# A change to a kernel

A Trainium2 kernel in raw Bass. Each change is traced through the code before it is run; then its result is given, and at the end why.

## The inputs

From the reference program:

~~~python
D_MODEL = 1024
BATCH = 1
SEQ = 256
DEPTH = 1
HEAD_DIM = 64
N_HEADS_MOBA = 8
N_HEADS_SB = 8
W_MOBA = N_HEADS_MOBA * HEAD_DIM
W_SB = N_HEADS_SB * HEAD_DIM
MOBA_BLOCK = 256
MOBA_TOPK = 3
Q_CHUNK = 128
PEER_HEADS = 8
PEER_NKEYS = 128
PEER_N_EXPERTS = PEER_NKEYS * PEER_NKEYS
PEER_QDIM = 256
PEER_HALF = PEER_QDIM // 2
PEER_TOPK = 16
PEER_TOK_CHUNK = 128
RMS_EPS = 1e-6
IN_SPLITS = [W_MOBA, W_MOBA, W_MOBA, W_SB, W_SB, W_SB, D_MODEL, D_MODEL]
IN_WIDTH = sum(IN_SPLITS)
DEPTH_2 = 2
GRID_W = 64
CTX_LEN = 256
N_MIXERS = 3
FFN_HIDDEN = -(-8 * D_MODEL // (3 * 256)) * 256
CONV_WIDTH = 3
MLA_HEADS = D_MODEL // 64
MLA_Q_LORA = 3 * D_MODEL // 4
MLA_KV_LORA = D_MODEL // 4
MLA_NOPE = 64
MLA_ROPE = 32
MLA_V = 64
DIFF_HEADS = 8
DIFF_HEAD_DIM = D_MODEL // (2 * DIFF_HEADS)
ROPE_THETA = 10000.0
NORM_EPS = 1e-6
Q_BLOCK = 128
_drawn_inputs = setup_inputs
def setup_inputs(seed=0):
    out = dict(first_inputs(seed))
    for name, value in second_inputs(seed + 1).items():
        if name != "x":
            out[name + "_2"] = value
    return out
def setup_inputs(seed=0):
    import zlib
    import numpy as np
    out = dict(_drawn_inputs(seed))
    spreads = {}
    factors = {'norm1_g': 3.566,
     'norm2_g': 2.682,
     'final_norm_g': 4.859,
     'ctx_2': 4.269,
     'norm_mix_g_2': 4.061,
     'norm_ffn_g_2': 19.633,
     'conv_b_2': 32.649,
     'mla_q_norm_g_2': 31.418,
     'mla_kv_norm_g_2': 42.054,
     'mla_qn_nope_g_2': 41.968,
     'mla_qn_rope_g_2': 64.0,
     'mla_kn_nope_g_2': 51.268,
     'mla_kn_rope_g_2': 52.587}
    for name, (base, spread) in spreads.items():
        noise = np.random.default_rng([zlib.crc32(name.encode()), seed]).standard_normal(out[name].shape)
        drawn = base * np.exp(spread * noise) if base else spread * noise
        out[name] = jnp.asarray(drawn.astype(out[name].dtype))
    for name, factor in factors.items():
        out[name] = (out[name] * factor).astype(out[name].dtype)
    return out
~~~

## The kernel

This version passes the check below. Parts that the changes do not touch are left out, as marked.

~~~python
from contextlib import ExitStack
import numpy as np
import concourse.bass as bass
from concourse import mybir
P = 128
T = 256
D = 1024
KD = D // P
HID = 2816
KH = HID // P
HEADS = 8
DH = 64
PH, KEYS, TOPK = 8, 128, 16
MH, NOPE, ROPE, MV = 16, 64, 32, 64
QH = NOPE + ROPE
QLAT, KVLAT = 768, 256
SLOTS = 4
SLOT = 2048
WIDE = SLOT // KD
BANKS = 4
# ... lines 21 to 28 left out
AX = mybir.AxisListType
def firsts(table):
    out, at = {}, 0
    for name, n in table:
        out[name] = at
        at += n
# ... lines 35 to 56 stand in the diff
        MATT.append(("value", (_s - 2) // 2))
    if _s - 1 < MH:
        MATT += [("turn", 2 * (_s - 1)), ("turn", 2 * (_s - 1) + 1)]
LOADED = ([("key", _n) for _n in range(8)] + [("value", _n) for _n in range(4)]
          + [("key", _n) for _n in range(8, 16)] + [("value", _n) for _n in range(4, 8)]
# ... lines 62 to 65 left out
for _n, _x in enumerate(LOADED):
    HEAD.append(_x)
    if _n >= 2 and (_n % 2 == 0 or _n >= 24):
        HEAD.append(_means.pop(0))
# ... lines 70 to 73 left out
PEER = []
for _s in range(8):
    PEER.append(("peer_q", _s))
    if _s >= 3 and _s % 2 == 1:
# ... lines 78 to 84 stand in the diff
          + layer0("lat", [("mixnorm_lat", 0, 1), ("conv_in_lat", 12, 12), ("mixnorm1_ctx", 0, 1)])
          + [("mixnorm1_lat", 0, 1), ("mla_in", 5, 6), ("qlat_norm", 0, 1),
             ("kvlat_norm", 0, 1), ("kpe_norm", 0, 1), ("kpe_turn", 0, 1), ("heads", 10, len(HEAD)),
             ("mla_attention", 0, len(MATT)), ("mla_out", 4, 4), ("ffnnorm1", 0, 1), ("up_1", 22, 22),
             ("down_1", 11, 4), ("turn_out", 0, 4)])
# ... lines 90 to 96 stand in the diff
RUN_OF = {"qkv": ("qkv", 0), "gates": ("qkv", 12), "peer_q": ("peer_q", 0), "conv_in_lat": ("conv_in_lat", 0), "up_lat": ("up_lat", 0), "down_lat": ("up_lat", 22),
          "up_1": ("up_1", 0), "down_1": ("up_1", 22)}
SPLIT_BEFORE = {}
_count = [0] * SLOTS
for _run, _n in RUNS:
    SPLIT_BEFORE[_run] = list(_count)
    for _j in range(_n):
        _count[(CHUNK[_run] + _j) % SLOTS] += 1
# ... lines 105 to 117 left out
CCOLS = firsts([("ident", 128), ("ones", 256), ("mean", 128), ("turn", 128), ("cos", T), ("sin", T),
                ("iota", 16), ("row", 2), ("eps", 1), ("end", 0),
                ("dist", 2 * T), ("strict", 2 * T), ("all", 0)])
def constants():
# ... lines 122 to 131 left out
    turn = np.zeros((QH, QH))
    for a in range(2):
        for j in range(half):
            lo = NOPE + a * axis + j
# ... lines 136 to 155 left out
def program(nc, w, consts_dram, out_dram):
    with ExitStack() as ctx:
        def sb(name, shape, dt=F32):
            return ctx.enter_context(nc.sbuf_tensor(name, shape, dt))
        def sem(name):
            return ctx.enter_context(nc.semaphore(name))
        bank = [ctx.enter_context(nc.psum_tensor(f"bank{b}", [P, 512], F32)) for b in range(BANKS)]
        wide = [ctx.enter_context(nc.psum_tensor(f"wide{b}", [P, 1024], F32)) for b in range(2)]
        sbank = [wide[b // 2][:, 512 * (b % 2):512 * (b % 2) + 512] for b in range(4)]
# ... lines 165 to 172 left out
        mod = sb("mod", [P, 2, 48, 2])
        gmod = sb("gmod", [P, 2, 2, KD, 2])
        h_lat = sb("h_lat", [P, KD, T])
        h_ctx = sb("h_ctx", [P, KD, T])
        nrm = sb("nrm", [P, KD, 2 * T])
        sq = sb("sq", [P, KD, T])
        std = sb("std", [P, 2, 2 * T])
        rstd = sb("rstd", [P, 2, 2 * T])
# ... lines 181 to 187 left out
        big = sb("big", [P, 10368])
        big_at = nc.sbuf_base - 4 * 10368
        more = sb("more", [P, 18432])
# ... lines 191 to 193 left out
        def view(a, at, *dims, dt=None):
            n = int(np.prod(dims))
            if dt is BF16:
                v = a[:, at:at + n // 2].bitcast(BF16)
            elif dt is not None:
                v = a[:, at:at + n].bitcast(dt)
            else:
                v = a[:, at:at + n]
            names = "abcd"[:len(dims)]
            return v.rearrange(f"p ({' '.join(names)}) -> p {' '.join(names)}",
                               **{x: d for x, d in zip(names, dims)})
# ... lines 205 to 217 stand in the diff
        vrows = view(more, 13568, P)
        brows = view(more, 13696, P)
        pq = view(big, 0, 16, T)
        keys_t = view(big, 4096, 16, P)
        keys = view(more, 14848, 16, P)
        x2_tok = view(big, 8320, 2, D)
        score = view(more, 14336, 2, 16, P)
# ... lines 225 to 234 left out
        cand = std[:, 1, 0:256]
        eq = std[:, 1, 256:512].rearrange("p (k m) -> p k m", k=TOPK)
        diags = ([rstd[:, 1, P * j:P * j + P] for j in range(4)] + [rstd[:, 0, T + P * j:T + P * j + P] for j in range(2)]
                 + [std[:, 0, T + P * j:T + P * j + P] for j in range(2)])
# ... lines 239 to 244 stand in the diff
        hid = view(big, 0, KH, T)
        w_hi = [over(f"high_weights{b}", [P, SLOT], more_at + 4 * SLOT * b) for b in range(SLOTS)]
        w_lo = [over(f"low_weights{b}", [P, SLOT], ring_at[b]) for b in range(SLOTS)]
        x_hi = over("high_input", [P, KD, T], more_at + 4 * 8192)
        x_lo = over("low_input", [P, KD, T], more_at + 4 * 10240)
        hid_lo = over("low_hidden", [P, KH, T], more_at + 4 * 12288)
        hid_hi = over("high_hidden", [P, KH, T], big_at)
        hid_raw = view(big, 5632, 2, 2, T)
# ... lines 253 to 265 left out
        ones = consts[:, CCOLS["ones"]:CCOLS["ones"] + 256]
        mean = consts[:, CCOLS["mean"]:CCOLS["mean"] + P]
        turn = consts[:, CCOLS["turn"]:CCOLS["turn"] + P]
# ... lines 269 to 280 left out
        s_context = sem("context_landed")
        s_masks = sem("masks_landed")
        s_keys = sem("keys_landed")
        w_landed = [sem(f"weights_landed{s}") for s in range(SLOTS)]
        w_free = [sem(f"weights_free{s}") for s in range(SLOTS)]
        full = [sem(f"bank_full{b}") for b in range(BANKS)]
# ... lines 287 to 294 left out
        s_soft_exp = sem("softmax_exp_done")
        s_arg = sem("stick_argument_ready")
        s_mod = sem("modulation_turned")
        m_landed = [sem(f"modulation_weights_landed{j}") for j in range(2)]
# ... lines 299 to 304 stand in the diff
        s_group = sem("peer_indices_ready")
        s_modded = sem("modulation_read")
        s_xtile = sem("peer_x_tile_ready")
# ... lines 308 to 319 left out
        w_split = [sem(f"split_weights{s}") for s in range(SLOTS)]
# ... lines 321 to 325 left out
        s_cvec = sem("conditioning_ready")
# ... lines 327 to 332 left out
        def steps(eng, first, count, size=4):
# ... lines 334 to 344 left out
        def bank_of(stage, s):
            return group(stage, s) % BANKS
        def wait_weights(eng, stage, s, i=0):
            c = CHUNK[stage] + s
            eng.wait_ge(w_landed[c % SLOTS], i * 16 + 16 * (c // SLOTS + 1))
        def wait_slot(eng, stage, s, i=0):
            c = CHUNK[stage] + s
            eng.wait_ge(w_free[c % SLOTS], i + (c // SLOTS + 1))
        def wait_full(eng, stage, s, i=0):
            g = group(stage, s)
            eng.wait_ge(full[g % BANKS], i + (g // BANKS + 1))
        def wait_free(eng, stage, s, i=0):
            g = group(stage, s)
            eng.wait_ge(free[g % BANKS], i + (g // BANKS + 1))
        def wait_emptied(eng, stage, s, i=0):
            g = group(stage, s)
            eng.wait_ge(free[g % BANKS], i + (g // BANKS + 2))
        def split_of(stage, s):
            run, off = RUN_OF[stage]
            n = off + s
            b = (CHUNK[run] + n) % SLOTS
            return run, n, b, SPLIT_BEFORE[run][b] + n // SLOTS + 1
        def wait_all_emptied(eng, stage, n):
            for s in range(max(0, n - BANKS), n):
                wait_emptied(eng, stage, s)
# ... lines 370 to 379 left out
        def _(sp):
            def load(stage, s, i, src, shape):
                wait_slot(sp, stage, s, i)
# ... lines 383 to 407 left out
            for b in range(SLOTS - 1):
                sp.sem_inc(w_free[b], 1)
            sp.dma_start(x_tok, w["x"][0].rearrange("(a p) d -> p a d", p=P)).then_inc(s_tokens, 16)
            sp.dma_start(consts[:, :], consts_dram[:, 0:CCOLS["end"]]).then_inc(s_tokens, 16)
# ... lines 412 to 414 left out
            def start(dst, src):
                sp.dma_start(dst, src).then_inc(s_vectors, 16)
# ... lines 417 to 429 left out
                start(vrows[r:r + 1, 0:NOPE], w[a])
                start(vrows[r:r + 1, NOPE:QH], w[b])
                start(vrows[r:r + 1, QH:P], w[b])
# ... lines 433 to 440 stand in the diff
            load_wide("gates", w["w_in"][0], 8, first=12 * WIDE)
            for stage, key in (("out_moba", "w_out_moba"), ("out_sb", "w_out_sb")):
                mv = w[key][0].rearrange("(k p) n -> p k n", p=P)
# ... lines 444 to 449 stand in the diff
            load_wide("mla_in", w["mla_w_in_2"][0], 4)
            mv = w["mla_w_in_2"][0].rearrange("(k p) n -> p k n", p=P)
            load("mla_in", 4, 0, mv[:, :, QLAT + KVLAT:QLAT + KVLAT + ROPE], (KD, ROPE))
# ... lines 453 to 460 left out
            wait_all_emptied(sp, "turn_out", 4)
            sp.dma_start(out_dram[0].rearrange("(a p) d -> p a d", p=P), out_tok).then_inc(s_out, 16)
            sp.wait_ge(s_out, 16)
        N_VECTORS = 16 * 18
        @block.gpsimd
        def _(pool):
# ... lines 467 to 491 left out
        def _(pe):
            def product(stage, rhs, kt, i, s, cols=WIDE, width=T, group=None):
# ... lines 494 to 504 left out
                mm.then_inc(full[bank_of(stage, g)], 1)
            def opens(stage, s, mm):
                mm.then_inc(w_free[(CHUNK[stage] + s - 1) % SLOTS], 1)
# ... lines 508 to 510 left out
            def turns(stage, g, pieces):
                wait_free(pe, stage, g)
                b = bank[bank_of(stage, g)]
                for col, src in pieces:
                    n, m = src.shape[0], src.shape[1]
                    mm = nc.tensor.transpose(b[0:m, col:col + n], src, ident[0:n, 0:n])
                mm.then_inc(full[bank_of(stage, g)], 1)
            def norm(r, stage, kt=KD, width=T, src=None):
# ... lines 519 to 524 left out
                mm.then_inc(full[bank_of(stage, 0)], 1)
# ... lines 526 to 530 left out
            def product_split(stage, i, s, n=None):
                _, _, slot, count = split_of(stage, s)
                pe.wait_ge(w_split[slot], i + count)
                wait_free(pe, stage, s, i)
                b = bank[bank_of(stage, s)]
                for m in range(2):
                    for k in range(KD):
                        if n is not None and m == 0:
                            pe.wait_ge(s_x_lo, KD * n + k + 1)
                        first, mm = three(
                            b[:, m * T:(m + 1) * T], x_hi[:, k, :], x_lo[:, k, :], slot,
                            lambda a: a.rearrange("p (k n) -> p k n", k=KD)[:, k, m * P:(m + 1) * P],
                            k == 0, k == KD - 1)
                        if m == k == 0:
                            opens(stage, s, first)
                mm.then_inc(full[bank_of(stage, s)], 1)
            def down_chunk_split(stage, j, s, i, first, last):
                _, _, slot, count = split_of(stage, s)
                pe.wait_ge(w_split[slot], i + count)
                for k in range(2):
                    for m in range(KD):
# ... lines 552 to 559 left out
                        if last and k == 1 and m % 2 == 1:
                            mm.then_inc(full[b], 1)
# ... lines 562 to 575 left out
            def down_chunk(stage, j, s, i, first, last):
                wait_weights(pe, stage, s, i)
                wt = ring[slot_of(stage, s)].rearrange("p (k n) -> p k n", k=2)
                for k in range(2):
                    for m in range(KD):
# ... lines 581 to 588 left out
                        if last and k == 1 and m % 2 == 1:
                            mm.then_inc(full[b], 1)
            def mod_chunk(j):
                pe.wait_ge(m_landed[j % 2], 16 * (j // 2 + 1))
                wait_free(pe, "mods", j)
                for k in range(KD):
                    rows = slice(32 * (k % 4), 32 * (k % 4) + 32)
                    mm = nc.tensor.matmul(bank[bank_of("mods", j)][rows, 0:WIDE], cvec[:, k, :], mod_w[j % 2][:, k, :],
                                          start=(k < 4), stop=(k >= 4))
                mm.then_inc(full[bank_of("mods", j)], 1)
            def mod_turn(j):
                wait_emptied(pe, "mods", j)
                for m in range(2):
                    mm = nc.tensor.matmul(sbank[3][:, 4 * j + 2 * m:4 * j + 2 * m + 2], mrow[:, j % 4, m * P:(m + 1) * P],
                                          sum4, start=True, stop=True)
                mm.then_inc(s_mod, 1)
            def lat(k):
                return nrm[:, k, T:2 * T]
            def con(k):
                return nrm[:, k, 0:T]
            def turn_tokens(stage, src):
                for g in range(4):
                    turns(stage, g, [(256 * a + 128 * t, src[:, t, (2 * g + a) * P:(2 * g + a + 1) * P])
                                     for a in range(2) for t in range(2)])
            pe.wait_ge(s_tokens, 32)
            turn_tokens("turn_x", x_tok)
            pe.wait_ge(s_vectors, N_VECTORS)
# ... lines 616 to 655 stand in the diff
                        mm = nc.tensor.matmul(sbank[b][:, t * T:(t + 1) * T],
# ... lines 657 to 690 stand in the diff
                    wait_weights(pe, stage, s)
                    for g in range(2 * s, 2 * s + 2):
                        wait_free(pe, stage, g)
                        for m in range(2):
                            col = (g % 2) * 256 + m * P
                            for k in range(4):
                                mm = nc.tensor.matmul(bank[bank_of(stage, g)][:, m * T:(m + 1) * T],
                                                      wt[:, k, col:col + P], o_t[:, 4 * n + k, :],
# ... lines 699 to 701 left out
                        mm.then_inc(full[bank_of(stage, g)], 1)
# ... lines 703 to 706 left out
            pe.wait_ge(s_keys, 16)
# ... lines 708 to 715 left out
            def peer_scores(g):
# ... lines 717 to 724 left out
                mm.then_inc(full[bank_of("peer_scores", g)], 1)
# ... lines 726 to 785 left out
            for m in range(2):
# ... lines 787 to 792 left out
                mm.then_inc(full[bank_of("mla_in", 3 + m)], 1)
# ... lines 794 to 801 left out
            mm.then_inc(full[bank_of("mla_in", 5)], 1)
# ... lines 803 to 808 left out
            nc.tensor.matmul(bank[bank_of("kpe_norm", 0)][NOPE:QH, :], mean[NOPE:QH, NOPE:QH],
                             square_wide(0)[NOPE:QH, :], start=True, stop=True)\
                .then_inc(full[bank_of("kpe_norm", 0)], 1)
            pe.wait_ge(s_norm, 12)
            wait_free(pe, "kpe_turn", 0)
            nc.tensor.matmul(bank[bank_of("kpe_turn", 0)][NOPE:QH, 0:T], turn[NOPE:QH, NOPE:QH],
                             kpe[NOPE:QH, T:2 * T], start=True, stop=True)\
                .then_inc(full[bank_of("kpe_turn", 0)], 1)
            for g, (kind, n) in enumerate(HEAD):
                if kind in ("key_mean", "query_mean"):
                    wait_emptied(pe, "heads", HEAD.index((kind.split("_")[0], n)))
# ... lines 820 to 857 left out
                mm.then_inc(full[bank_of("heads", g)], 1)
# ... lines 859 to 861 left out
            for s in range(MH + 2):
# ... lines 863 to 868 left out
                if s >= 2:
# ... lines 870 to 872 left out
                    for half in range(2):
                        wait_emptied(pe, "mla_attention", MATT.index(("turn", 2 * n + half)))
                    if n % 2 == 0:
                        wait_free(pe, "mla_attention", g)
                    lo = MV * (n % 2)
# ... lines 878 to 880 left out
                    if n % 2 == 1:
                        mm.then_inc(full[bank_of("mla_attention", g)], 1)
                if 1 <= s <= MH:
                    n = s - 1
                    pe.wait_ge(s_prob_v, HEADS + n + 1)
# ... lines 886 to 894 left out
            for g in range(4):
                turns("turn_out", g, [(P * a, h_lat[:, 4 * (g % 2) + a, (g // 2) * P:(g // 2) * P + P]) for a in range(4)])
        @block.scalar
# ... lines 898 to 903 stand in the diff
                src = bank[b][rows, cols]
                if len(dst.shape) == 3:
                    src = src.rearrange("p (a n) -> p a n", a=dst.shape[1])
                more_args = {} if bias is None else {"bias": bias}
                nc.scalar.activation(dst, src, func, scale=scale, **more_args).then_inc(free[b], 1)
            def leaves(stage, n, dst, per=2, **kw):
                for j, s, i in steps(act, 0, n):
                    where = bass.ds(j * per, per) if not isinstance(j, int) else slice(j * per, j * per + per)
                    leave(stage, s, dst[:, where, :], i, **kw)
# ... lines 913 to 915 left out
            def high(stage, s, i=0):
                run, n, b, _ = split_of(stage, s)
                wait_weights(act, run, n, i)
                nc.scalar.activation(w_hi[b][:, :], ring[b][:, :], ACT.Copy).then_inc(w_high[b], 1)
            def high_input(n, shift):
                for k in range(KD):
                    act.wait_ge(s_scaled, KD * n + k + 1)
                    if shift is None:
                        nc.scalar.activation(x_hi[:, k, :], nrm[:, k, T:2 * T], ACT.Copy).then_inc(s_x_hi, 1)
# ... lines 925 to 943 left out
            act.wait_ge(s_cvec, 1)
            for s, name in enumerate(("c", "c_ctx")):
                nc.scalar.activation(cvec[:, :, s], vec[:, VROWS[name]:VROWS[name] + 8], ACT.Silu).then_inc(s_cvec, 1)
            def load_mods(j):
                mv = w["mod_w_2"][j // MODS].rearrange("(k p) n -> p k n", p=P)
                nc.scalar.dma_start(mod_w[j % 2], mv[:, :, WIDE * (j % MODS):WIDE * (j % MODS) + WIDE])\
# ... lines 950 to 953 left out
            def mod_rows(j):
                if j >= 4:
                    act.wait_ge(s_mod, j - 3)
# ... lines 957 to 979 stand in the diff
                    if s < HEADS:
                        for t in range(2):
                            last = nc.scalar.activation(prob[:, s % 3, t, :], logit[:, s % 3, t, :], ACT.Exp,
                                                        bias=small[:, s, t:t + 1], accum_out=small[:, s, 2 + t:3 + t])
                        last.then_inc(s_soft_exp, 1)
# ... lines 985 to 1000 stand in the diff
                high("peer_q", s)
            root("norm2", D)
            high_input(1, None)
            for g in range(4):
                leave("turn_keys", g, keys_t[:, 4 * g:4 * g + 4, :])
            for g in range(2):
                leave("turn_x2", g, x2_tok[:, 1, 512 * g:512 * g + 512])
# ... lines 1008 to 1030 left out
            for quad in range(SLOTS_P // 4):
                act.wait_ge(s_dot, 4 * quad + 4)
                lo = 4 * (quad % 4)
                nc.scalar.activation(gelus[:, lo:lo + 4], dots[:, lo:lo + 4], ACT.Gelu).then_inc(s_gelu, 1)
                if quad == P // 4 - 1:
                    nc.scalar.activation(wide[0][:, :], x2_tok[:, 1, :], ACT.Copy).then_inc(s_xtile, 1)
# ... lines 1037 to 1044 left out
                if quad % (P // 4) == P // 4 - 1:
                    act.wait_ge(s_vdone, 4 * quad + 4)
                    nc.scalar.activation(x2_tok[:, 0, :], wide[1][:, :], ACT.Copy).then_inc(s_ptok, 1)
# ... lines 1048 to 1093 left out
            for s in range(MH + 2):
                if s < MH:
                    act.wait_ge(s_soft_in, HALVES + s + 1)
                    for t in range(2):
                        n = 2 * s + t
                        nc.scalar.activation(mprob[:, s % 2, t, :], sbank[n % 4], ACT.Exp, scale=QH ** -0.5,
                                             bias=msmall[:, s, t:t + 1], accum_out=msmall[:, s, 2 + t:3 + t])\
                            .then_inc(sc_free[n % 4], 1)
                if s >= 2 and s % 2 == 1:
                    leave("mla_attention", MATT.index(("value", (s - 2) // 2)), o_mla[:, (s - 2) // 2, :],
                          cols=slice(0, T))
# ... lines 1105 to 1116 left out
        def _(v):
            for b in range(4):
                v.sem_inc(sc_free[b], 1)
            v.sem_inc(s_hid, 2)
            nc.vector.memset(cvec[:, :, :], 0.0).then_inc(s_cvec, 1)
            counted = [0]
            def settle(instruction):
                counted[0] += 1
                instruction.then_inc(s_step, 1)
                v.wait_ge(s_step, counted[0])
# ... lines 1127 to 1130 left out
            def apply_norm(r, root_stage, kt, src, gain, dst, shift=None, width=T, rows=slice(0, P)):
                wait_emptied(v, root_stage, 0)
                settle(nc.vector.reciprocal(rstd[rows, 0, 0:width], std[rows, 0, 0:width]))
                for k in range(kt):
                    last = nc.vector.scalar_tensor_tensor(dst(k), src(k), gain(k), rstd[rows, 0, 0:width],
                                                          ALU.mult, ALU.mult)
                if shift is not None:
                    settle(last)
                    for k in range(kt):
                        last = nc.vector.tensor_scalar(dst(k), dst(k), shift(k), None, ALU.add)
                last.then_inc(s_norm, 1)
                v.wait_ge(s_norm, r + 1)
            def low(stage, s, i=0):
                _, _, b, count = split_of(stage, s)
                v.wait_ge(w_high[b], i + count)
                tt(w_lo[b][:, :], ring[b][:, :], w_hi[b][:, :].bitcast(F32), ALU.subtract)\
                    .then_inc(w_split[b], 1)
            def norm_split(n, stage, gain, shift=None):
# ... lines 1149 to 1152 left out
                if n == 0:
                    wait_emptied(v, "vectors", 0)
                    v.sem_inc(s_sq_free, 1)
                settle(nc.vector.reciprocal(rstd[:, 0, 0:T], std[:, 0, 0:T]))
                for k in range(KD + 1):
# ... lines 1158 to 1160 left out
                    if k >= 1:
# ... lines 1162 to 1164 left out
                        if shift is None:
                            last = tt(x_lo[:, m, :], lat(m), hi, ALU.subtract)
                        else:
                            last = nc.vector.scalar_tensor_tensor(x_lo[:, m, :], lat(m), shift(m), hi,
                                                                  ALU.add, ALU.subtract)
                        last.then_inc(s_x_lo, 1)
                v.wait_ge(s_x_lo, KD * (n + 1))
                v.sem_inc(s_norm, 1)
            def mod_norm_split(n, stage, layer, i):
                norm_split(n, stage, lambda k: gmod[:, layer, i, k, 0:1], lambda k: mod[:, layer, 24 * i + k, 0:1])
            def hidden_split(up, dn, n):
                for j, s, i in steps(v, 0, 11, 2):
# ... lines 1177 to 1182 left out
                    tt(raw, raw, bank[b][:, :].rearrange("p (a t) -> p a t", a=2), ALU.mult).then_inc(free[b], 1)
# ... lines 1184 to 1200 left out
            def residual_bank(stage, layer, i, h, who, g):
                wait_full(v, stage, g)
                b = bank_of(stage, g)
                for m in range(2):
                    k = 2 * g + m
                    last = nc.vector.scalar_tensor_tensor(
                        h[:, k, :], bank[b][:, m * T:(m + 1) * T], mod[:, layer, 24 * i + 16 + k, who:who + 1],
                        h[:, k, :], ALU.mult, ALU.add)
                last.then_inc(free[b], 1)
# ... lines 1210 to 1213 left out
            def hidden_pair(up, j, s, i):
# ... lines 1215 to 1217 left out
                here = some(hid, j * 2, 2)
                tt(here, here, bank[b][:, :].rearrange("p (a t) -> p a t", a=2), ALU.mult).then_inc(free[b], 1)
            def convolve(name, n):
# ... lines 1221 to 1224 left out
                for k in range(KD):
                    last = nc.vector.tensor_scalar(cproj[:, 8 + k, :], z[:, k, 0:T], vcol("conv_k", k),
                                                   vcol("conv_b", k), ALU.mult, ALU.add)
                settle(last)
                for tap in (1, 2):
                    for k in range(KD):
                        last = nc.vector.scalar_tensor_tensor(
                            cproj[:, 8 + k, :], z[:, k, tap:tap + T], vcol("conv_k", 8 * tap + k), cproj[:, 8 + k, :],
                            ALU.mult, ALU.add)
                    settle(last)
# ... lines 1235 to 1241 stand in the diff
                settle(tt(mod[:, layer], sbank[3][:, 96 * layer:96 * layer + 96].rearrange("p (m s) -> p m s", s=2),
                          spread_last(modb[:, 48 * layer:48 * layer + 48], 2), ALU.add))
                for i, name in enumerate(("mix", "ffn")):
                    a = VROWS[name] + 8 * layer
                    last = nc.vector.scalar_tensor_tensor(gmod[:, layer, i], mod[:, layer, 24 * i + 8:24 * i + 16, :],
                                                          1.0, spread_last(vec[:, a:a + 8], 2), ALU.add, ALU.mult)
                settle(last)
            v.wait_ge(s_masks, 16)
            def front(n):
# ... lines 1251 to 1260 left out
                else:
                    if n - 3 >= HEADS:
                        v.wait_ge(s_prob_s, n - 3 - HEADS + 1)
                    tt(logit[:, c], scores, strict, ALU.add).then_inc(sc_free[b], 1)
                    v.wait_ge(sc_free[b], n // 3 + 2)
                    nc.vector.scalar_tensor_tensor(expo[:, c], logit[:, c], -1.0, logit[:, c], ALU.mult, ALU.min)\
                        .then_inc(s_soft_in, 1)
            def back(n):
                c = n % 3
                v.wait_ge(s_soft_exp, n + 1)
                if n < HEADS:
# ... lines 1272 to 1280 stand in the diff
            for s in range(HALVES + 1):
                if s < HALVES:
# ... lines 1283 to 1290 stand in the diff
                    here = gate[:, 8 * n + 2 * g:8 * n + 2 * g + 2, :]
                    tt(here, here, bank[b][:, :].rearrange("p (a t) -> p a t", a=2), ALU.mult).then_inc(free[b], 1)
                wait_all_emptied(v, stage, 4)
            tt(gate[:, 0:8, :], gate[:, 0:8, :], gate[:, 8:16, :], ALU.add).then_inc(s_mixed, 1)
            modulation(0)
            modulation(1)
            v.sem_inc(s_modded, 1)
            tt(sq[:, :, :], h_ctx[:, :, :], h_ctx[:, :, :], ALU.mult).then_inc(s_sq, 1)
            for g in range(4):
                wait_full(v, "mix", g)
                b = bank_of("mix", g)
                here = h_lat[:, 2 * g:2 * g + 2, :]
                tt(here, here, bank[b][:, :].rearrange("p (a t) -> p a t", a=2), ALU.add).then_inc(free[b], 1)
            apply_norm(1, "mixnorm_ctx", KD, lambda k: h_ctx[:, k, :], lambda k: gmod[:, 0, 0, k, 1:2], con,
                       lambda k: mod[:, 0, k, 1:2])
            wait_all_emptied(v, "mix", 4)
# ... lines 1307 to 1309 left out
            def choose(g, at):
                rows = [score[:, g // PH, 2 * (g % PH) + b, :] for b in range(2)]
                if at == 0:
                    wait_emptied(v, "peer_scores", g // 2)
                    for b in range(2):
                        last = nc.vector.max(top[:, b, 0:8], rows[b])
                    settle(last)
                    for b in range(2):
                        nc.vector.max_index(top_i[:, b, 0:8], top[:, b, 0:8], rows[b])
                        last = nc.vector.match_replace(rows[b], top[:, b, 0:8], rows[b], -3.4e38)
                    settle(last)
                    for b in range(2):
                        last = nc.vector.max(top[:, b, 8:16], rows[b])
                    settle(last)
                    for b in range(2):
                        last = nc.vector.max_index(top_i[:, b, 8:16], top[:, b, 8:16], rows[b])
# ... lines 1326 to 1346 left out
            def pair(b):
# ... lines 1348 to 1356 left out
            def weigh(quad):
                v.wait_ge(s_gelu, quad + 1)
                lo = 4 * (quad % 4)
                tt(wts[:, lo:lo + 4], gelus[:, lo:lo + 4], gates_p[:, 4 * quad:4 * quad + 4], ALU.mult)\
                    .then_inc(s_wts, 1)
            def add_tile(t):
                v.wait_ge(s_pturn, t + 1)
                here = h_lat[:, :, P * t:P * t + P]
                tt(here, here, wide[1].rearrange("p (k n) -> p k n", k=KD), ALU.add).then_inc(s_padd, 1)
            def ctx_part(kind, s):
                if kind == "conv_in" and s == 11:
                    convolve("ctx", 12)
                if kind == "conv_out":
                    residual_bank("conv_out_ctx", 0, 0, h_ctx, 1, s)
                    if s == 3:
                        wait_all_emptied(v, "conv_out_ctx", 4)
                        tt(sq[:, :, :], h_ctx[:, :, :], h_ctx[:, :, :], ALU.mult).then_inc(s_sq, 1)
# ... lines 1374 to 1419 left out
            tt(sq[:, :, :], h_ctx[:, :, :], h_ctx[:, :, :], ALU.mult).then_inc(s_sq, 1)
# ... lines 1421 to 1434 left out
            for k in range(2):
                last = tt(square_wide(k, every), kvlat[:, k, :], kvlat[:, k, :], ALU.mult)
            last.then_inc(s_sq, 1)
# ... lines 1438 to 1445 left out
            nc.vector.tensor_tensor(std[rope, 0, 0:T], bank[b][rope, 0:T], sin[rope, :], ALU.mult).then_inc(free[b], 1)
            settle(tt(kpe[rope, T:2 * T], kpe[rope, T:2 * T], cos[rope, :], ALU.mult))
            tt(kpe[rope, T:2 * T], kpe[rope, T:2 * T], std[rope, 0, 0:T], ALU.add).then_inc(s_kpe, 1)
# ... lines 1449 to 1456 left out
            for s in range(9):
# ... lines 1458 to 1460 left out
                if s >= 1:
# ... lines 1462 to 1465 left out
                    pair = q[0:QH, 2 * n:2 * n + 2, :]
# ... lines 1467 to 1471 left out
            for s in range(MH + 1):
                if s < MH:
                    for t in range(2):
                        n = 2 * s + t
                        v.wait_ge(sc_full[n % 4], SCORED[n % 4] + n // 4 + 1)
                        last = nc.vector.tensor_reduce(msmall[:, s, 4 + t:5 + t], sbank[n % 4], AX.X, ALU.max, negate=True)
# ... lines 1478 to 1480 left out
                if s >= 1:
# ... lines 1482 to 1486 left out
                    for t in range(2):
                        last = nc.vector.tensor_scalar(mprob[:, m % 2, t, :], mprob[:, m % 2, t, :],
# ... lines 1489 to 1499 left out
def kernel(**inputs):
# ... lines 1501 to 1509 left out
    consts = nc.dram_tensor("in_consts_dram", arrays["in_consts_dram"].shape, F32, kind="ExternalInput").ap()
# ... lines 1511 to 1514 left out
~~~

## The check

Each version is built for the chip and then run in the instruction-level simulator with its race detector on. The run must end, and the outputs must be finite and agree with the reference within bounds. A version can fail by a data race, a semaphore race, a deadlock, NaN or inf, wrong values, a read of memory that it has not written, or a refusal by the build. The simulator fills memory that was never written with NaN and refuses most reads of bytes that still belong to an earlier tile. The race detector takes semaphore waits and drains, with what follows from them, as order. Queue order serves between TensorE's matmuls and transposes, except in the row-tile case below; on another engine it does not order a compute instruction's write after an earlier compute instruction's read, whatever the distance. It also counts as data races, when nothing orders them, two engines on one PSUM bank and 32-partition quadrant, reads included; two matmuls from different row tiles of one tiling mode into one bank and quadrant; and two Pool instructions in which different Q7 cores both read or both write the same 16 partitions, the cores being counted from each operand's start partition. A wait on an engine's compute instruction covers its earlier compute instructions. Most reads of SBUF or PSUM bytes last written under another tensor's name are refused, padding included.

## Change 1, to the kernel above

~~~diff
--- before.py
+++ after.py
@@ -35,22 +35,25 @@
     return out
 HALVES = 2 * HEADS
 MODS = 24
+FIRST = 6
+BEAT = dict(zip([0, 1, 2, 3, 4, 5, 6, 7, 8, 10, 11, 13, 14, 16], range(FIRST, 20)))
+MOD_LAG = 2
+def chunk_name(c):
+    return ("qkv", c) if c < 12 else ("gates", c - 12)
+def beat_mods(s):
+    return [j for j in (2 * (FIRST + s), 2 * (FIRST + s) + 1) if j < 2 * MODS]
 EARLY = []
-for _s in range(12):
-    EARLY += [("qkv", _s), ("mods", _s)]
-EARLY += [("turn_ctx", _g) for _g in range(4)]
-for _s in range(8):
-    EARLY += [("gates", _s), ("mods", 12 + _s)]
-MOD_STEP = [[] for _ in range(HALVES + 3)]
-for _j in range(20, 2 * MODS):
-    MOD_STEP[(_j - 20) * 17 // 28 + 1].append(_j)
-ATT = []
+for _s in range(FIRST):
+    EARLY += [("mods", 2 * _s), ("qkv", _s), ("mods", 2 * _s + 1)]
 for _s in range(HALVES + 3):
-    ATT += [("mod", _j) for _j in MOD_STEP[_s]]
+    EARLY += [("mods", _j) for _j in beat_mods(_s)[:1]]
+    if _s in BEAT:
+        EARLY.append(chunk_name(BEAT[_s]))
+    EARLY += [("mods", _j) for _j in beat_mods(_s)[1:]]
+    if _s == 4:
+        EARLY += [("turn_ctx", _g) for _g in range(4)]
     if 2 <= _s < HALVES + 2:
-        ATT.append(("turn", _s - 2))
-    if _s >= 3 and (_s - 3) % 2 == 1:
-        ATT.append(("value", (_s - 3) // 2))
+        EARLY.append(("turn", _s - 2))
 MATT = []
 for _s in range(1, MH + 2):
     if _s >= 2 and _s % 2 == 0:
@@ -78,7 +81,7 @@
         PEER.append(("peer_scores", _s // 2 - 1))
 PEER += [("peer_scores", _g) for _g in range(3, 8)]
 STAGES = ([("turn_x", 0, 4), ("vectors", 0, 2), ("norm1", 0, 1), ("early", 0, len(EARLY)), ("qkv", 12, 0),
-           ("gates", 8, 0), ("attention", 0, len(ATT)), ("out_moba", 2, 4), ("out_sb", 2, 4), ("mix", 4, 4),
+           ("gates", 8, 0), ("out_moba", 2, 4), ("out_sb", 2, 4), ("mix", 4, 4),
            ("mixnorm_ctx", 0, 1), ("norm2", 0, 1), ("turn_keys", 0, 4), ("turn_x2", 0, 2),
            ("peer", 0, len(PEER)), ("peer_q", 8, 0)]
           + layer0("ctx", [("conv_in_ctx", 12, 12)]) + [("norm_final", 0, 1)]
@@ -90,7 +93,6 @@
 CHUNK = firsts([(n, c) for n, c, _ in STAGES])
 GROUP = firsts([(n, g) for n, _, g in STAGES])
 PLACE = {x: GROUP["early"] + n for n, x in enumerate(EARLY)} | {x: GROUP["peer"] + n for n, x in enumerate(PEER)}
-PLACE |= {("mods", j): GROUP["attention"] + ATT.index(("mod", j)) for j in range(20, 2 * MODS)}
 def group(stage, s):
     return PLACE[stage, s] if (stage, s) in PLACE else GROUP[stage] + s
 RUNS = [("qkv", 20), ("peer_q", 8), ("conv_in_lat", 12), ("up_lat", 33), ("up_1", 33)]
@@ -205,13 +207,14 @@
         qk = view(big, 0, 16, T)
         gate = view(big, 4096, 16, T)
         vtok = view(big, 8192, 2, 1024)
-        logit = view(more, 0, 3, 2, T)
-        prob = view(more, 1536, 3, 2, T)
-        expo = view(more, 3072, 3, 2, T)
-        soft = view(more, 4608, 3, 2, T)
-        prob_t = view(more, 6144, 2, 2, T)
-        o_t = view(more, 7168, 8, T)
-        small = view(more, 9216, 16, 8)
+        logit = view(more, 12288, 3, 2, T)
+        prob = view(more, 14848, 3, 2, T)
+        expo = view(more, 16384, 3, 2, T)
+        soft = ([rstd[:, c, :].rearrange("p (a t) -> p a t", a=2) for c in range(2)]
+                + [view(more, 17920, 2, T)])
+        prob_t = [std[:, c, :].rearrange("p (a t) -> p a t", a=2) for c in range(2)]
+        o_t = nrm[:, :, T:2 * T]
+        small = view(big, 10240, 16, 8)
         x_tok = view(more, 9472, 2, D)
         ctx_tok = view(big, 4096, 2, D)
         masks = view(more, 13824, 4 * T)
@@ -239,6 +242,7 @@
         ubuf = [view(more, D * j, D) for j in range(UBUFS)]
         vbuf = [view(more, D * (UBUFS + j), D) for j in range(VBUFS)]
         mod_w = [sq[:, :, :], nrm[:, :, 0:T]]
+        heads_out = sbank[3][:, T:2 * T]
         mrow = rows_m[:, :].rearrange("p (j n) -> p j n", j=4)
         cproj = view(big, 0, 24, T)
         z = view(big, 6144, KD, T + 2)
@@ -299,6 +303,9 @@
         s_sq_free = sem("squares_free")
         s_prob_v = sem("probs_ready_by_vector")
         s_prob_s = sem("probs_ready_by_scalar")
+        s_pair = sem("head_pair_ready")
+        s_pair_free = sem("head_pair_free")
+        s_gated = sem("gates_ready")
         s_mixed = sem("mixed_ready")
         s_shift = sem("peer_shifted_ready")
         s_pexp = sem("peer_exp_done")
@@ -433,8 +440,6 @@
             for s in range(3, 12):
                 if s == 4:
                     sp.dma_start(ctx_tok, w["ctx_2"][0].rearrange("(a p) d -> p a d", p=P)).then_inc(s_context, 16)
-                if s == 8:
-                    sp.dma_start(keys, w["peer_sub_keys"][0].rearrange("h b n c -> n (h b) c")).then_inc(s_keys, 16)
                 if s == 6:
                     sp.dma_start(masks, consts_dram[:, CCOLS["end"]:CCOLS["all"]]).then_inc(s_masks, 16)
                 load("qkv", s, 0, wi[:, :, s * WIDE:(s + 1) * WIDE], (KD, WIDE))
@@ -444,6 +449,8 @@
                 for s in range(2):
                     load(stage, s, 0, mv[:, :, s * 512:(s + 1) * 512], (4, 512))
             load_wide("mix", w["w_mix_out"][0], 4)
+            sp.wait_ge(s_pair_free, HALVES // 2 + 1)
+            sp.dma_start(keys, w["peer_sub_keys"][0].rearrange("h b n c -> n (h b) c")).then_inc(s_keys, 16)
             load_wide("peer_q", w["peer_w_q"][0], 8)
             load_layer0("ctx", "conv_in_ctx")
             load_layer0("lat", "conv_in_lat")
@@ -616,40 +623,39 @@
             turns("vectors", 0, [(0, vrows[0:VROWS["end"], :])])
             turns("vectors", 1, [(0, brows[0:96, :])])
             norm(0, "norm1")
-            for s in range(12):
+            def qkv_chunk(s):
                 if s % 6 < 4:
                     product_split("qkv", 0, s, 0 if s == 0 else None)
-                else:
-                    _, _, slot, count = split_of("qkv", s)
-                    pe.wait_ge(w_split[slot], count)
-                    wait_free(pe, "qkv", s)
-                    high, low = (a[slot].rearrange("p (k n) -> p k n", k=KD) for a in (w_hi, w_lo))
-                    for t in range(2):
-                        out = bank[bank_of("qkv", s)][:, t * WIDE:(t + 1) * WIDE]
-                        here = slice(t * P, (t + 1) * P)
-                        for k in range(KD):
-                            mm = nc.tensor.matmul(out, x_hi[:, k, here], high[:, k, :], start=(k == 0), stop=False)
-                            if t == k == 0:
-                                opens("qkv", s, mm)
-                            nc.tensor.matmul(out, x_lo[:, k, here], high[:, k, :], start=False, stop=False)
-                            mm = nc.tensor.matmul(out, x_hi[:, k, here], low[:, k, :], start=False, stop=(k == KD - 1))
-                    mm.then_inc(full[bank_of("qkv", s)], 1)
-                if s == 0:
-                    pe.wait_ge(s_cvec, 3)
-                mod_chunk(s)
-                if s:
-                    mod_turn(s - 1)
-            pe.wait_ge(s_context, 16)
-            turn_tokens("turn_ctx", ctx_tok)
-            for s in range(8):
-                product_split("gates", 0, s)
-                mod_chunk(12 + s)
-                mod_turn(11 + s)
-            wait_emptied(pe, "qkv", 10)
-            wait_emptied(pe, "qkv", 11)
+                    return
+                _, _, slot, count = split_of("qkv", s)
+                pe.wait_ge(w_split[slot], count)
+                wait_free(pe, "qkv", s)
+                high, low = (a[slot].rearrange("p (k n) -> p k n", k=KD) for a in (w_hi, w_lo))
+                for t in range(2):
+                    out = bank[bank_of("qkv", s)][:, t * WIDE:(t + 1) * WIDE]
+                    here = slice(t * P, (t + 1) * P)
+                    for k in range(KD):
+                        mm = nc.tensor.matmul(out, x_hi[:, k, here], high[:, k, :], start=(k == 0), stop=False)
+                        if t == k == 0:
+                            opens("qkv", s, mm)
+                        nc.tensor.matmul(out, x_lo[:, k, here], high[:, k, :], start=False, stop=False)
+                        mm = nc.tensor.matmul(out, x_hi[:, k, here], low[:, k, :], start=False, stop=(k == KD - 1))
+                mm.then_inc(full[bank_of("qkv", s)], 1)
+            def mods(j):
+                mod_chunk(j)
+                if j >= MOD_LAG:
+                    mod_turn(j - MOD_LAG)
+            pe.wait_ge(s_cvec, 3)
+            for s in range(FIRST):
+                mods(2 * s)
+                qkv_chunk(s)
+                mods(2 * s + 1)
+            wait_emptied(pe, "qkv", 3)
             for s in range(HALVES + 3):
                 if s < HALVES:
                     b, kind, h = s % 3, s // HEADS, s % HEADS
+                    if s == HEADS:
+                        wait_emptied(pe, "qkv", 9)
                     pe.wait_ge(sc_free[b], s // 3 + 1)
                     lo = DH * (h % 2)
                     for t in range(2):
@@ -657,34 +663,44 @@
                                               qk[lo:lo + DH, 8 * kind + h // 2, t * P:(t + 1) * P],
                                               qk[lo:lo + DH, 8 * kind + 4 + h // 2, :], start=True, stop=True)
                     mm.then_inc(sc_full[b], 1)
-                for j in MOD_STEP[s]:
-                    mod_chunk(j)
-                    mod_turn(j - 1)
+                for j in beat_mods(s)[:1]:
+                    mods(j)
+                if s in BEAT:
+                    stage, c = chunk_name(BEAT[s])
+                    if stage == "qkv":
+                        qkv_chunk(c)
+                    else:
+                        product_split(stage, 0, c)
+                for j in beat_mods(s)[1:]:
+                    mods(j)
+                if s == 4:
+                    pe.wait_ge(s_context, 16)
+                    turn_tokens("turn_ctx", ctx_tok)
                 if 2 <= s < HALVES + 2:
                     n = s - 2
                     if n < HEADS:
                         pe.wait_ge(s_prob_v, n + 1)
                     else:
                         pe.wait_ge(s_prob_s, n - HEADS + 1)
-                    turns("attention", ATT.index(("turn", n)),
-                          [(256 * a + 128 * t, prob[:, n % 3, t, a * P:(a + 1) * P])
-                           for a in range(2) for t in range(2)])
+                    turns("turn", n, [(256 * a + 128 * t, prob[:, n % 3, t, a * P:(a + 1) * P])
+                                      for a in range(2) for t in range(2)])
                 if s >= 3:
                     n = s - 3
                     kind, h = n // HEADS, n % HEADS
-                    g = ATT.index(("value", n // 2))
-                    b = bank[bank_of("attention", g)]
-                    wait_emptied(pe, "attention", ATT.index(("turn", n)))
+                    if h == 0:
+                        wait_emptied(pe, "qkv", 5 + 6 * kind)
+                    wait_emptied(pe, "turn", n)
                     if n % 2 == 0:
-                        wait_free(pe, "attention", g)
+                        pe.wait_ge(s_pair_free, n // 2 + 1)
                     lo = DH * (n % 2)
                     for a in range(2):
-                        mm = nc.tensor.matmul(b[lo:lo + DH, 0:T], vtok[:, a, 512 * kind + DH * h:512 * kind + DH * h + DH],
-                                              prob_t[:, n % 2, a, :], start=(a == 0), stop=(a == 1))
+                        mm = nc.tensor.matmul(heads_out[lo:lo + DH, :], vtok[:, a, 512 * kind + DH * h:512 * kind + DH * h + DH],
+                                              prob_t[n % 2][:, a, :], start=(a == 0), stop=(a == 1))
                     if n % 2 == 1:
-                        mm.then_inc(full[bank_of("attention", g)], 1)
-            mod_turn(2 * MODS - 1)
-            wait_all_emptied(pe, "attention", len(ATT))
+                        mm.then_inc(s_pair, 1)
+            for j in range(2 * MODS - MOD_LAG, 2 * MODS):
+                mod_turn(j)
+            pe.wait_ge(s_pair_free, HALVES // 2 + 1)
             for n, stage in enumerate(("out_moba", "out_sb")):
                 for s in range(2):
                     wt = ring[slot_of(stage, s)].rearrange("p (k n) -> p k n", k=4)
@@ -898,6 +914,7 @@
         def _(act):
             for b in range(BANKS):
                 act.sem_inc(free[b], 1)
+            act.sem_inc(s_pair_free, 1)
             def leave(stage, g, dst, i=0, cols=slice(0, 512), rows=slice(0, P), func=ACT.Copy, scale=1.0, bias=None):
                 wait_full(act, stage, g, i)
                 b = bank_of(stage, g)
@@ -957,23 +974,23 @@
                 leave("mods", j, mrow[:, j % 4, :], cols=slice(0, WIDE))
                 if j + 2 < 2 * MODS:
                     load_mods(j + 2)
-            for s in range(12):
+            def leave_chunk(c):
+                stage, s = chunk_name(c)
                 kind, n = s // 6, s % 6
-                high("qkv", s + 3)
-                if n < 4:
+                if stage == "gates":
+                    leave("gates", s, gate[:, 2 * s:2 * s + 2, :])
+                elif n < 4:
                     leave("qkv", s, qk[:, 8 * kind + 2 * n:8 * kind + 2 * n + 2, :], scale=DH ** -0.5 if n < 2 else 1.0)
                 else:
                     at = 512 * kind + 256 * (n - 4)
                     leave("qkv", s, vtok[:, :, at:at + 256])
-                mod_rows(s)
-            leaves("turn_ctx", 4, h_ctx)
-            for s in range(8):
-                if s + 3 < 8:
-                    high("gates", s + 3)
-                leave("gates", s, gate[:, 2 * s:2 * s + 2, :], func=ACT.Sigmoid)
-                mod_rows(12 + s)
+            for s in range(FIRST):
+                high("qkv", s + 3)
+                mod_rows(2 * s)
+                leave_chunk(s)
+                mod_rows(2 * s + 1)
             for s in range(HALVES + 3):
-                for j in MOD_STEP[s]:
+                for j in beat_mods(s)[:1]:
                     mod_rows(j)
                 if s < HALVES:
                     act.wait_ge(s_soft_in, s + 1)
@@ -985,16 +1002,29 @@
                     else:
                         nc.scalar.activation(expo[:, s % 3], expo[:, s % 3], ACT.Exp).then_inc(a_step, 1)
                         act.wait_ge(a_step, s - HEADS + 1)
-                        nc.scalar.activation(soft[:, s % 3], expo[:, s % 3], ACT.Ln, bias=ones[:, 0:1])\
+                        nc.scalar.activation(soft[s % 3], expo[:, s % 3], ACT.Ln, bias=ones[:, 0:1])\
                             .then_inc(s_soft_exp, 1)
                 if HEADS < s <= HALVES:
                     n = s - 1
                     act.wait_ge(s_arg, n - HEADS + 1)
                     nc.scalar.activation(prob[:, n % 3], logit[:, n % 3], ACT.Exp).then_inc(s_prob_s, 1)
+                if s in BEAT:
+                    leave_chunk(BEAT[s])
+                for j in beat_mods(s)[1:]:
+                    mod_rows(j)
+                if s == 4:
+                    leaves("turn_ctx", 4, h_ctx)
                 if 2 <= s < HALVES + 2:
-                    leave("attention", ATT.index(("turn", s - 2)), prob_t[:, (s - 2) % 2])
+                    leave("turn", s - 2, prob_t[(s - 2) % 2])
                 if s >= 3 and (s - 3) % 2 == 1:
-                    leave("attention", ATT.index(("value", (s - 3) // 2)), o_t[:, (s - 3) // 2, :], cols=slice(0, T))
+                    act.wait_ge(s_pair, (s - 3) // 2 + 1)
+                    nc.scalar.activation(o_t[:, (s - 3) // 2, :], heads_out, ACT.Copy).then_inc(s_pair_free, 1)
+                if s in BEAT and BEAT[s] + 3 < 20:
+                    high("qkv", BEAT[s] + 3)
+            wait_all_emptied(act, "gates", 8)
+            for n in range(2):
+                here = gate[:, 8 * n:8 * n + 8, :]
+                nc.scalar.activation(here, here, ACT.Sigmoid).then_inc(s_gated, 1)
             wait_full(act, "mix", 3)
             root("mixnorm_ctx", D)
             for s in range(3):
@@ -1235,7 +1265,7 @@
                 tt(cproj[:, 0:8, :], cproj[:, 0:8, :], cproj[:, 8:16, :], ALU.mult).then_inc(s_conv, 1)
             wait_all_emptied(v, "turn_x", 4)
             norm_split(0, "norm1", lambda k: vcol("norm1", k))
-            for s in range(3, 20):
+            for s in range(3, FIRST + 3):
                 low("qkv", s)
             def modulation(layer):
                 v.wait_ge(s_mod, MODS * (layer + 1))
@@ -1272,9 +1302,9 @@
                     settle(nc.vector.reciprocal(small[:, n, 4:6], small[:, n, 2:4]))
                     tt(prob[:, c], prob[:, c], spread_last(small[:, n, 4:6], T), ALU.mult).then_inc(s_prob_v, 1)
                 else:
-                    settle(nc.vector.scalar_tensor_tensor(soft[:, c], logit[:, c], 0.0, soft[:, c], ALU.max, ALU.add))
+                    settle(nc.vector.scalar_tensor_tensor(soft[c], logit[:, c], 0.0, soft[c], ALU.max, ALU.add))
                     for t in range(2):
-                        last = nc.vector.tensor_tensor_scan(expo[:, c, t, ::-1], ones, soft[:, c, t, ::-1], 0.0,
+                        last = nc.vector.tensor_tensor_scan(expo[:, c, t, ::-1], ones, soft[c][:, t, ::-1], 0.0,
                                                             ALU.mult, ALU.add)
                     settle(last)
                     tt(logit[:, c], logit[:, c], expo[:, c], ALU.subtract).then_inc(s_arg, 1)
@@ -1283,8 +1313,10 @@
                     front(s)
                 if s >= 1:
                     back(s - 1)
-            wait_all_emptied(v, "gates", 8)
+                if s in BEAT and BEAT[s] + 3 < 20:
+                    low("qkv", BEAT[s] + 3)
             for n, stage in enumerate(("out_moba", "out_sb")):
+                v.wait_ge(s_gated, n + 1)
                 for g in range(4):
                     wait_full(v, stage, g)
                     b = bank_of(stage, g)
~~~

### Trace

1. The diff, hunk by hunk.
 - Schedule tables: `ATT` and `MOD_STEP` go. `FIRST = 6`, `BEAT`, `MOD_LAG = 2`, and one `EARLY` list now order the four `bank` PSUM banks over mods, qkv, gates, turn_ctx and turn groups.
 - `STAGES` and `PLACE`: the attention stage goes.
 - Views: `logit`, `prob`, `expo` and `soft[2]` move up in `more`. `soft[0..1]` go to `rstd`, `prob_t` to `std`, `o_t` to the upper half of `nrm`, `small` to `big` 10240.
 - `heads_out = sbank[3][:, T:2 * T]` is a new PSUM place for the value products.
 - Semaphores `s_pair`, `s_pair_free` and `s_gated` are new.
 - SP: the `keys` load moves behind `s_pair_free` at 9.
 - PE: chunks, mods, scores, turns and values interleave per beat. `mod_turn` lags by two, and the last two come after the loop.
 - ACT: the same interleave, a copy out of `heads_out`, and late sigmoids on `gate`.
 - Vector: `low` moves into the beats, `soft` is indexed as a list, and `s_gated` waits replace the gates wait.

2. Space in `more` (18432 words). `logit` is 12288 to 13824, `masks` 13824 to 14848, `prob` 14848 to 16384, `expo` 16384 to 17920, `soft[2]` 17920 to 18432: exact, with no overlap. `w_hi` (0 to 8192), `x_hi` (to 10240) and `x_lo` (to 12288) stay alive below them. `logit` slot 2 (13312 to 13824) covers `vrows` and `brows`. Their last readers are the "vectors" transposes. The vector engine waits `wait_emptied(v, "vectors", 0)` in `norm_split`, and the later products it waits on follow group 1 on the PE. In `big`, `vtok` ends at 10240 and `small` fills 10240 to 10368, which is the end.

3. Does the `keys` DMA (14848 to 16896) hit a live `prob` or `expo`? SP waits `s_pair_free` at 9, which is the initial 1 plus 8 copies. The eighth copy follows value 15, hence the turn of `prob` 15. The scans and exps precede that, so this closes.

4. `gate` (`big` 4096 to 8192) covers `ctx_tok` (4096 to 6144). `BEAT[6] = 12` makes gates 0 the first write into it, in beat 6. The turn_ctx transposes run in beat 4, earlier on the PE, and ACT waits for the full bank of gates 0, so they are complete.

5. Weight chunks: ACT's `high("qkv", BEAT[s] + 3)` overwrites the slot of chunk `BEAT[s] - 1`, whose product was emptied by an earlier `leave_chunk`. In beat 0 that is chunk 9 over the slot of chunk 5. The PE needs chunk 9 in beat 3, and `low` for it runs at the end of vector beat 0. No cycle shows. `mod_rows(j)` waits `s_mod >= j - 3`, that is `mod_turn(j - 4)`, which the PE issued within `mods(j - 2)`. This holds too.

6. `std` and `rstd`: the norm1 values were consumed by the vector reciprocal and `norm_split` before beat 0. ACT's first `prob_t` write comes after turn 0, which follows `s_prob_v` from the vector engine. `o_t` replaces norm1's `lat` rows. Their vector readers are covered by `s_x_lo`, on which the PE waited at chunk 0, and ACT reaches `o_t` only through `s_pair`. The halves read by `mod_w[1]` are columns 0 to T, disjoint from `o_t`.

7. `heads_out` shares its bank with another user. `mod_turn(j)` writes `sbank[3][:, 4 * j + 2 * m:4 * j + 2 * m + 2]`, columns 0 to 191; `heads_out` is columns 256 to 511 of the same 2 KiB bank, `wide[1]`'s second. Does a `mod_turn`'s `start=True` spoil a value accumulation? The two matmuls of one head (`a` 0 and 1) are adjacent on the PE with nothing between them, so cleared bits do no harm: the finished data stay.

8. Can ACT's read of `heads_out` meet a PE `mod_turn` write? ACT does `act.wait_ge(s_pair, (s - 3) // 2 + 1)` and then reads all 128 partitions of `heads_out`. `mod_turn` writes [128, 2] outputs, so every quadrant is shared. The Trainium skill's PSUM page says that TensorE writing and ScalarE reading one bank and quadrant at once collide, disjoint columns included.

9. First trip. In beat 4 (n = 1) the PE's value matmul increments `s_pair` to 1. Beat 5 on the PE then has: scores behind `sc_free[2] >= 2`, which the vector engine gives from `front(2)`; `mod_chunk(22)` behind `m_landed[0]` and its bank; then `mod_turn(20)` behind `wait_emptied(pe, "mods", 20)`. The bank of mods 22 was last used four groups earlier. The sequence is turn_ctx 0, 1, 2, 3, turn 2, mods 22, so that group is turn_ctx 1. ACT's beat 4 order is mod_rows(20), which also issues the load for 22, then chunk 10, mod_rows(21), turn_ctx, turn 2, and only then the `heads_out` copy. Every one of the PE's waits is met by ACT work before the copy. The first `s_pair_free` wait that covers this copy is at n = 2, later in beat 5, behind `mod_turn(20)`.

10. A middle trip. Beat 10 has n = 7 and raises `s_pair` to 4. Beat 11 has mods(34), hence `mod_turn(32)`, which waits for mods 32, emptied at the start of ACT's beat 10. The bank wait is again for a group at or before turn 8, which ACT empties before the copy. The same gap is open.

11. Last trip. Beat 18 (n = 15) gives `s_pair` 8, and directly after the loop stands `for j in range(2 * MODS - MOD_LAG, 2 * MODS): mod_turn(j)`. `mod_turn(46)` waits only for mods 46, emptied in beat 17. `pe.wait_ge(s_pair_free, HALVES // 2 + 1)` comes one line after the loop. So PE writes of columns 184 to 191 and ACT's copy of columns 256 to 511 are unordered in one bank.

12. Could some other chain order them? The copy's completion shows through `s_pair_free` or through a later ACT increment. Between value and `mod_turn` in steps 9 and 11 the PE waits on none of those. ACT's copy cannot come before the value matmul either, because it waits `s_pair`. Nothing closes the pair.

13. Remaining places: the sigmoids follow `wait_all_emptied(act, "gates", 8)`, and the vector engine waits `s_gated`. `s_pair_free` is raised by ACT alone, its first increment included, so no semaphore race appears there.

14. Weighing: no deadlock, space overrun or stale read showed in the printed lines. The unordered bank sharing recurs through the loop and after it, and it depends on no lucky timing for the detector to count it. The forecast is a data race on `wide[1]`'s second bank, first between the `heads_out` copy of beat 4 and `mod_turn(20)`.

Verdict before the run: it fails with a data race (chance of passing: 5 in 100).

### Result

The version failed with a data race.

~~~text
PsumBankConflict: PSUM bank conflict (core 0): PE WRITE(wide1) and the earlier Activation READ(wide1) both use PSUM bank 7, partitions 0-31, and nothing orders them: the earlier instruction is Activation instruction #105 and engine PE is only synchronized with Activation instructions through #101.
Prior Instruction I-10175 : ACT Activation wait:S[head_pair_ready]>=1 out=[dt.float32@nrm_set+256:[[4096, 128], [1, 256]]] in=[dt.float32@wide1_set+768:[[1024, 128], [1, 256]], 0, 1, 0] func=ActivationFunctionType.Copy  update:S[head_pair_free]++1
Current Instruction I-3662 :  PE Matmult wait:S[bank_free3]>=11 out=[dt.float32@wide1_set+592:[[1024, 128], [1, 2]]] in=[dt.float32@consts_set+1168:[[1171, 128], [1, 2]], dt.float32@rows_m_set:[[1024, 128], [1, 128]]] start_tensor_calc=True stop_tensor_calc=True tile_size=(128, 128) tile_position=(0, 0) 
~~~

## Trying a fix

Step 9 found this fault, and step 11 its twin after the loop. PE's write at `wide1_set+592` is column 80, `mod_turn(20)`; Activation #105 reads `heads_out` at +768. A repair must place the `s_pair_free` waits ahead of the next `mod_turn`, since no bank is spare.

~~~diff
--- before.py
+++ after.py
@@ -664,4 +664,6 @@
                                               qk[lo:lo + DH, 8 * kind + 4 + h // 2, :], start=True, stop=True)
                     mm.then_inc(sc_full[b], 1)
+                if s >= 3 and s % 2 == 1:
+                    pe.wait_ge(s_pair_free, (s - 3) // 2 + 1)
                 for j in beat_mods(s)[:1]:
                     mods(j)
@@ -691,6 +693,4 @@
                         wait_emptied(pe, "qkv", 5 + 6 * kind)
                     wait_emptied(pe, "turn", n)
-                    if n % 2 == 0:
-                        pe.wait_ge(s_pair_free, n // 2 + 1)
                     lo = DH * (n % 2)
                     for a in range(2):
@@ -699,7 +699,7 @@
                     if n % 2 == 1:
                         mm.then_inc(s_pair, 1)
+            pe.wait_ge(s_pair_free, HALVES // 2 + 1)
             for j in range(2 * MODS - MOD_LAG, 2 * MODS):
                 mod_turn(j)
-            pe.wait_ge(s_pair_free, HALVES // 2 + 1)
             for n, stage in enumerate(("out_moba", "out_sb")):
                 for s in range(2):
~~~

Each copy follows an odd head, so the wait in the next, odd beat now precedes both of its `mod_turn` calls; beat 5 asks for 2, the initial 1 plus one copy. The tail asks for 9 first. A deadlock would need ACT's copy to wait on PE work of the next beat, and its printed work before the copy needs only the same beat. A hidden second fault in the large reordering remains the main risk. Chance of passing: 80 in 100.

The patched version passed the check.

The pass confirms that the moved waits leave no pair that the detector counts, and no deadlock; none of the three hunks ran alone, and the patched version was not run on a chip. The word "must" in the try is too strong: the value products could also go back to the four-bank ring, as before the change. The patch cures the fault: each odd-beat `mod_turn` from beat 5 on, and the tail, now follows the copy. The placement also holds that beat's first `mod_chunk` behind the copy. By the code, a wait just before the first `mod_turn` would order the pair too, with the weight chunk still behind it; that form was not run.

## Why change 1 failed

The rule that decides is in the check and on the Trainium skill's PSUM page: two engines conflict per bank and 32-partition quadrant, whatever the columns. Before the change, value products used the four-bank ring, where `wait_free` and `leave` ordered PE and ACT, and in the attention loop only `mod_turn` wrote `sbank[3]`.

On a chip, an overlap of the two would raise `PSUM_COLLISION`, and the page reports wrong data for a colliding read.

The trace in hindsight. Steps 8, 9 and 11 decided it and hold. Recounted and confirmed: turn_ctx 1 as the earlier user of the bank of mods 22, columns 0 to 191 against 256 to 511, `s_pair_free` at 9 for SP, and columns 184 to 191 for the last two turns.

Step 9's claim that the vector engine gives `sc_free[2] >= 2` from `front(2)` rests on left-out lines; the message agrees with the step's conclusion. Its sentence that ACT work meets every one of the PE's waits is too wide, as the step itself gives `sc_free[2]` to the vector engine. The pairs of steps 10 and 11 are not in the message, but the patched version orders them too.

The patched version keeps the views and the `s_pair` and `s_pair_free` increments, so its pass bears out the conclusions of steps 2 to 6 for the simulator.

To carry over. When a change moves a matmul output into spare columns of a PSUM bank that still serves another purpose, check that each access to that bank and quadrant, reads included, is ordered with every access to it by another engine, since disjoint columns give no protection.
